# A change to a kernel

A Trainium2 kernel in raw Bass for eight cores. Each change is traced through the code before it is run; then its result is given, and at the end why.

## The inputs

From the reference program:

~~~python
D_MODEL = 1024
BATCH = 1
SEQ = 1024
DEPTH = 1
DN_HEADS = 8
DN_HEAD_DIM = 128
DN_WIDTH = DN_HEADS * DN_HEAD_DIM
DN_CONV = 4
DN_CHUNK = 64
SB_HEADS = 8
SB_HEAD_DIM = 128
SB_WIDTH = SB_HEADS * SB_HEAD_DIM
SB_BLOCK = 128
D_FF = 2816
FFN_CONV = 3
EPS = 1e-6
DN_QKV_END = 3 * DN_WIDTH
DN_A_END = DN_QKV_END + DN_HEADS
DN_B_END = DN_A_END + DN_HEADS
DN_G_END = DN_B_END + DN_WIDTH
SB_QKV_END = DN_G_END + 3 * SB_WIDTH
IN_WIDTH = SB_QKV_END + 2 * D_MODEL
SPLIT_IDX = (DN_QKV_END, DN_A_END, DN_B_END, DN_G_END, SB_QKV_END)
kernel_name = 'hybrid_gdn_stickbreak_convffn'
_drawn_inputs = setup_inputs
def setup_inputs(seed: int = 0) -> dict:
    key = jax.random.key(seed)
    ks = jax.random.split(key, 20)
    L = DEPTH
    nrm = lambda k, shape, fan_in: jax.random.normal(k, shape, jnp.float32) * (fan_in ** -0.5)
    gain = lambda k, shape: 1.0 + 0.02 * jax.random.normal(k, shape, jnp.float32)
    x = jax.random.normal(ks[0], (BATCH, SEQ, D_MODEL), jnp.float32)
    norm1_w = gain(ks[1], (L, D_MODEL))
    w_in = nrm(ks[2], (L, D_MODEL, IN_WIDTH), D_MODEL)
    dn_conv_w = nrm(ks[3], (L, DN_CONV, 3 * DN_WIDTH), DN_CONV)
    dn_A_log = jnp.log(jax.random.uniform(ks[4], (L, DN_HEADS), jnp.float32, 1.0, 16.0))
    dt = jnp.exp(jax.random.uniform(ks[5], (L, DN_HEADS), jnp.float32, np.log(1e-3), np.log(1e-1)))
    dn_dt_bias = dt + jnp.log(-jnp.expm1(-dt))
    dn_norm_w = gain(ks[6], (L, DN_HEAD_DIM))
    w_proj_dn = nrm(ks[7], (L, DN_WIDTH, D_MODEL), DN_WIDTH)
    w_proj_sb = nrm(ks[8], (L, SB_WIDTH, D_MODEL), SB_WIDTH)
    w_out = nrm(ks[9], (L, D_MODEL, D_MODEL), D_MODEL)
    norm2_w = gain(ks[10], (L, D_MODEL))
    ffn_w_up = nrm(ks[11], (L, D_MODEL, 2 * D_FF), D_MODEL)
    ffn_conv_w = nrm(ks[12], (L, FFN_CONV, 2 * D_FF), FFN_CONV)
    ffn_w_down = nrm(ks[13], (L, D_FF, D_MODEL), D_FF)
    norm_f_w = gain(ks[14], (D_MODEL,))
    return {'x': x, 'norm1_w': norm1_w, 'w_in': w_in, 'dn_conv_w': dn_conv_w,
            'dn_A_log': dn_A_log, 'dn_dt_bias': dn_dt_bias, 'dn_norm_w': dn_norm_w,
            'w_proj_dn': w_proj_dn, 'w_proj_sb': w_proj_sb, 'w_out': w_out,
            'norm2_w': norm2_w, 'ffn_w_up': ffn_w_up, 'ffn_conv_w': ffn_conv_w,
            'ffn_w_down': ffn_w_down, 'norm_f_w': norm_f_w}
def setup_inputs(seed=0):
    import zlib
    import numpy as np
    out = dict(_drawn_inputs(seed))
    spreads = {}
    factors = {'norm1_w': 3.724, 'dn_norm_w': 8.0, 'norm2_w': 12.62, 'norm_f_w': 8.264}
    for name, (base, spread) in spreads.items():
        noise = np.random.default_rng([zlib.crc32(name.encode()), seed]).standard_normal(out[name].shape)
        drawn = base * np.exp(spread * noise) if base else spread * noise
        out[name] = __import__('jax').numpy.asarray(drawn.astype(out[name].dtype))
    for name, factor in factors.items():
        out[name] = (out[name] * factor).astype(out[name].dtype)
    return out
~~~

## The kernel

This version passes the check below. Parts that the changes do not touch are left out, as marked.

~~~python
from contextlib import ExitStack
import numpy as np
import concourse.bass as bass
from concourse import mybir
P = 128
CORES = 8
F32 = mybir.dt.float32
F32R = mybir.dt.float32r
BF16 = mybir.dt.bfloat16
ALU = mybir.AluOpType
ACT = mybir.ActivationFunctionType
EPS = 1e-6
BIG = 1e30
HEADS = 8
HALF = 512
LEVELS = 7
FFN_TAPS = 3
DN_TAPS = 4
HALO = FFN_TAPS - 1
OWN = P + HALO
QOWN = OWN + DN_TAPS - 1
# ... lines 22 to 25 left out
CHUNK_SLOT = LEVEL_SLOT + 2 * (LEVELS - 1)
# ... lines 27 to 29 left out
DN_V, DN_K, SB_V, SB_K = range(4)
DN_Q, DN_G, SB_Q = range(3)
BIG_UNITS, OWN_UNITS = 4, 3
OWN_RING = 3
# ... lines 34 to 42 left out
PART_SLOT = [t for t, parts in enumerate(PARTS_IN_SLOT) for _ in range(parts)]
# ... lines 44 to 47 left out
def delta_steps():
    pe = ["k0", "k1", "q", "gk0", "gk1", "gq", "v0", "v1", "kk0", "kk1", "qk", "y0", "y1"]
    act = ["sqk", "lnk", "sqq", "lnq", "rk", "ck", "kd0", "kd1", "eg", "eD", "eT", "vb0", "vb1"]
    dve = ["gk", "gc", "gq", "nb", "D0", "D1", "T", "L0", "L1", "at", "cq", "y0", "y1"]
    pool = [f"C{level}" for level in range(LEVELS)]
    for level in range(1, LEVELS):
        pe += [f"P{level}", f"X{level}", f"Y{level}"]
        act += [f"P{level}", f"K{level}"]
        dve += [f"X{level}", f"Y{level}"]
# ... lines 57 to 65 left out
SCANS = 4
# ... lines 67 to 76 left out
def build(nc, x_t, norm1, w_frame, w_own, w_ab, conv, a_log, dt_bias, dn_norm, w_tail, norm2,
          ffn_conv, norm_f, out):
    KB, T = x_t.shape[1], x_t.shape[2]
    D = KB * P
    TB = T // P
    FB = ffn_conv.shape[1] // 2
    SCALE = float(P) ** -0.5
    OWN_FIRST = T - OWN
    HKEYS = T - P
# ... lines 86 to 90 left out
    DOWN_RING = 3
    DOWN_LAG = 2
    whole = ExitStack()
    with whole:
        def sem(name):
            return whole.enter_context(nc.semaphore(name))
        def sb(name, shape, dt=F32, ctx=whole):
            return ctx.enter_context(nc.sbuf_tensor(name, shape, dt))
        identf, ones = sb("identf", [P, P]), sb("ones", [P, P])
        identb = sb("identb", [P, P], BF16)
        eps, eps_q = sb("eps", [P, 1]), sb("eps_q", [P, 1])
        n1_own = sb("n1_own", [P, KB, QOWN])
        x_own = sb("x_own", [P, KB, OWN])
        rstd_rows = sb("rstd_rows", [P, T])
        o_dn, o_sb = sb("o_dn", [P, HEADS, OWN]), sb("o_sb", [P, HEADS, OWN])
        w_raw = [sb(f"w_raw{i}", [P, KB, P]) for i in (0, 1)]
        w_hi = [sb(f"w_hi{i}", [P, KB, P], F32R) for i in (0, 1)]
        w_lo = [sb(f"w_lo{i}", [P, KB, P], F32R) for i in (0, 1)]
        wo = [sb(f"wo{i}", [P, KB, P]) for i in range(OWN_RING)]
        scratch = sb("scratch", [P, KB, T])
# ... lines 111 to 117 stand in the diff
        sv = sb("sv", [P, TB, P])
        keep, beta = C1, X
        aT = sb("aT", [P, TB, OWN])
        hkeep, hbeta = C0[0:HALO, 0:HKEYS], Y2[0:HALO, 0:HKEYS]
        nq, eg = sb("nq", [P, 2 * P]), sb("eg", [P, 2 * P])
        cq, decT = sb("cq", [P, 2 * P]), sb("decT", [P, 2 * P])
        pre_q, sig_o = sb("pre_q", [P, QOWN]), sb("sig_o", [P, OWN])
        ng = [sb(f"ng{i}", [P, OWN]) for i in (0, 1)]
        nsq = [sb(f"nsq{i}", [P, OWN]) for i in (0, 1)]
        S, rr, vnew = sb("S", [P, P]), sb("rr", [P, P]), sb("vnew", [P, P])
        osq = sb("osq", [P, OWN])
        orow = osq
        sums, logs, rows = sb("sums", [P, 2, TB]), sb("logs", [P, 2, TB]), sb("rows", [P, 3, TB])
        inv = sb("inv", [P, TB])
        G, BETA, NBEG, EGL, EGLAST = range(5)
        tab = sb("tab", [P, HEADS, 5, TB])
        cwt = sb("cwt", [P, HEADS, 3, DN_TAPS])
        dnw = sb("dnw", [P, 1])
        tri, pos_mask, neg_mask = sb("tri", [P, P]), sb("pos_mask", [P, P]), sb("neg_mask", [P, P])
        z_mask = sb("z_mask", [P, P], BF16)
        level_mask = sb("level_mask", [P, LEVELS, P], BF16)
        psum = whole.enter_context(nc.psum_tensor("psum", [P, 8, HALF], F32))
        gemm_bank = [psum[:, 0, :], psum[:, 1, :]]
        z_bank = psum[:, 2:4, :].rearrange("p b n -> p (b n)")
        z_pair = [psum[:, 2, :], psum[:, 3, :]]
# ... lines 143 to 148 stand in the diff
        hi_split, lo_split = sem("hi_split"), sem("lo_split")
        gemm_halves, gemm_read = sem("gemm_halves"), sem("gemm_read")
        own_landed = [sem(f"own_landed{i}") for i in range(OWN_RING)]
        own_done, own_read = sem("own_done"), sem("own_read")
        conv_taps, sigmoids, silus = sem("conv_taps"), sem("sigmoids"), sem("silus")
        delta_products, delta_act = sem("delta_products"), sem("delta_act")
        delta_vec, delta_pool = sem("delta_vec"), sem("delta_pool")
        attn_products, attn_act = sem("attn_products"), sem("attn_act")
        attn_vec, attn_pool = sem("attn_vec"), sem("attn_pool")
        gates_done, x_rstd = sem("gates_done"), sem("x_rstd")
        def chunk(n):
            return slice(n * P, (n + 1) * P)
        def halves(i):
            return slice(i * HALF, (i + 1) * HALF)
        def unit(h, u):
            return BIG_UNITS * h + u
        def own_unit(h, u):
            return OWN_UNITS * h + u
        def head_of(h, u):
            head = h - 1 if u == SB_K else h
            return head if 0 <= head < HEADS else None
# ... lines 170 to 183 left out
        def split_lo(pool, U):
# ... lines 185 to 187 left out
            pool.tensor_tensor(w_lo[U % 2][:, :, :], w_raw[U % 2][:, :, :],
                               w_hi[U % 2][:, :, :].bitcast(F32), ALU.subtract).then_inc(lo_split, 1)
        def splits_at(h, t):
            made = []
            for u in range(BIG_UNITS):
                if head_of(h, u) is None:
                    continue
                U = unit(head_of(h, u), u) + 2
# ... lines 196 to 198 left out
        def own_products(pe, O, width, act_rows, ks=range(8)):
# ... lines 200 to 203 left out
            for k in ks:
                mm = pe.matmul(own_bank(O, width), wo[O % OWN_RING][:, k, :], act_rows[:, k, QOWN - width:QOWN],
                               start=(k == 0), stop=(k == KB - 1))
            if ks[-1] == KB - 1:
                mm.then_inc(own_done, 1)
# ... lines 209 to 215 left out
        def pe_project(pe, h, t, n1_hi, n1_lo, rows_wait=None, between=None):
            for (u, half, k), slot in zip(PARTS, PART_SLOT):
# ... lines 218 to 224 left out
                U = unit(head_of(h, u), u)
# ... lines 226 to 233 left out
                for j, (w, a) in enumerate(((w_hi, n1_hi), (w_hi, n1_lo), (w_lo, n1_hi))):
                    mm = pe.matmul(gemm_bank[half], w[U % 2][:, k, :], a[:, k, halves(half)],
                                   start=(k == 0 and j == 0), stop=(k == KB - 1 and j == 2))
                if k == KB - 1:
                    mm.then_inc(gemm_halves, 1)
                if between is not None:
                    between(u, KB * half + k)
        CONVOLVED = {DN_V: (nv, "v", 2), DN_K: (nk, "k", 1)}
        def act_project(act, h, t):
            for (u, half), done in HALF_DONE.items():
                if u in CONVOLVED and t == done + 5:
                    y, name, _ = CONVOLVED[u]
# ... lines 246 to 249 left out
            for u, done in OWN_DONE.items():
                O = own_unit(h, u)
# ... lines 252 to 265 left out
        def normed(v, dst, products, width, signal):
            v.tensor_tensor(dst, products, rstd_rows[:, T - width:T], ALU.mult).then_inc(signal, 1)
        def vec_project(v, h, t):
            for (u, half), done in HALF_DONE.items():
# ... lines 270 to 272 left out
                U = unit(head, u)
                v.wait_ge(gemm_halves, 2 * U + half + 1)
                if u in CONVOLVED:
                    if half == 0 and (h or u == DN_K):
                        v.wait_ge(conv_taps, step(h, CONVS, "v13") if u == DN_K else step(h - 1, CONVS, "k13"))
                    dst = pre[:, DN_TAPS - 1 + half * HALF:DN_TAPS - 1 + (half + 1) * HALF]
                else:
                    if head:
                        v.wait_ge(attn_products, step(head - 1, A_PE, "v1" if u == SB_V else "hz"))
                    dst = (nsv if u == SB_V else nsk)[:, halves(half)]
                if U == 0:
                    v.wait_ge(x_rstd, half + 1)
                v.tensor_tensor(dst, gemm_bank[half], rstd_rows[:, halves(half)], ALU.mult).then_inc(gemm_read, 1)
            for u, done in OWN_DONE.items():
                O = own_unit(h, u)
# ... lines 288 to 294 left out
                else:
                    if h >= 2:
                        used = (delta_vec, step(h - 2, D_DVE, "no")) if u == DN_G else \
# ... lines 298 to 300 left out
            for (u, half), first in CONV_START.items():
                y, name, row = CONVOLVED[u]
                j = t - first
                if not 0 <= j < DN_TAPS or h == HEADS:
                    continue
                U = unit(h, u)
                if j == 0:
                    v.wait_ge(gemm_read, 2 * U + half + 1)
                    if h and half == 0:
                        v.wait_ge(*((delta_products, step(h - 1, D_PE, "v1")) if u == DN_V else
                                    (delta_act, step(h - 1, D_ACT, "ck"))))
                at = DN_TAPS - 1 - j + half * HALF
                conv_tap(v, y[:, halves(half)], pre[:, at:at + HALF], cwt[:, h, row, :], j,
# ... lines 314 to 320 left out
        def pool_project(pool, h, t):
            for (u, half), first in CONV_START.items():
                y, name, _ = CONVOLVED[u]
                if t == first + 4:
                    pool.wait_ge(sigmoids, step(h, SILUS, f"{name}{half}"))
                    pool.tensor_tensor(y[:, halves(half)], y[:, halves(half)], sig[:, halves(half)],
                                       ALU.mult).then_inc(silus, 1)
            if t == Q_CONV + 4:
                pool.wait_ge(sigmoids, step(h, SILUS, "q"))
                pool.tensor_tensor(nq[:, O0:2 * P], nq[:, O0:2 * P], sig_o[:, :], ALU.mult).then_inc(silus, 1)
            if t == G_SIG:
                pool.wait_ge(sigmoids, step(h, SILUS, "g"))
                pool.tensor_tensor(ng[h % 2][:, :], ng[h % 2][:, :], sig_o[:, :], ALU.mult).then_inc(silus, 1)
        def first(n):
            return slice(n * P // 2, (n + 1) * P // 2)
        def second(n):
            return slice(T // 2 + n * P // 2, T // 2 + (n + 1) * P // 2)
        def to_next(tile, level, r, dst):
            s = 1 << level
            if level == LEVELS - 1:
                return tile.rearrange("p (n i) -> p n i", i=s), dst.rearrange("p (n r i) -> p n r i", r=2, i=s)[:, :, r, :]
            return (tile.rearrange("p (g q i) -> p g q i", q=2, i=s),
# ... lines 343 to 348 stand in the diff
            return None, None
        def chunk_at(t):
            if CHUNK_SLOT <= t < NORM_SLOT:
                return (t - CHUNK_SLOT) // 3, (t - CHUNK_SLOT) % 3
            return None, None
        OWN_COLS = {TB - 2: slice(O0, P), TB - 1: slice(P, 2 * P)}
        def pe_delta(pe, h, t):
            def turn(i, bank, src):
                for q in range(4):
                    tr = pe.transpose(bank[:, chunk(q)], src[:, chunk(4 * i + q)], identf[:, :])
                tr.then_inc(delta_products, 1)
            def as_rows(bank, table, chunks):
                for q, n in enumerate(chunks):
                    tr = pe.transpose(bank[:, chunk(q)], table[:, n:n + 1].to_broadcast([P, P]), identf[:, :])
                tr.then_inc(delta_products, 1)
            if t == 0:
                pe.wait_ge(silus, step(h, SILUS, "k1"))
                if h:
                    pe.wait_ge(attn_vec, step(h - 1, A_DVE, "ht"))
                    pe.wait_ge(attn_act, step(h - 1, A_ACT, "o"))
                for i in (0, 1):
                    turn(i, side_bank[i], nk)
            if t == 1:
                pe.wait_ge(silus, step(h, SILUS, "g"))
                if h:
                    pe.wait_ge(delta_vec, step(h - 1, D_DVE, "no"))
                    pe.wait_ge(delta_act, step(h - 1, D_ACT, "lno"))
                for q in (0, 1):
                    tr = pe.transpose(dbank[0][:, chunk(q)], nq[:, chunk(q)], identf[:, :])
                tr.then_inc(delta_products, 1)
            if t == 3:
                pe.wait_ge(delta_vec, step(h, D_DVE, "gk"))
# ... lines 381 to 383 left out
            if t == 5:
                pe.wait_ge(delta_vec, step(h, D_DVE, "gq"))
                as_rows(dbank[1], rows[:, 0, :], (TB - 2, TB - 1))
            if t == 6:
                for i in (0, 1):
                    pe.wait_ge(delta_act, step(h, D_ACT, f"kd{i}"))
                    turn(i, side_bank[i], nv)
            if t == 7:
                for i in (0, 1):
                    pe.wait_ge(delta_vec, step(h, D_DVE, f"D{i}"))
                    for q in range(4):
                        mm = pe.matmul(z_pair[i][:, chunk(q)], ck[:, chunk(4 * i + q)], ck[:, chunk(4 * i + q)],
                                       start=True, stop=True)
                    mm.then_inc(delta_products, 1)
            if t == 8:
                for n, cols in OWN_COLS.items():
                    mm = pe.matmul(dbank[0][:, 2 * P + cols.start:2 * P + cols.stop], ck[:, chunk(n)], nq[:, cols],
                                   start=True, stop=True)
                mm.then_inc(delta_products, 1)
            if t == 11:
                pe.wait_ge(delta_vec, step(h, D_DVE, "at"))
                pe.wait_ge(delta_act, step(h, D_ACT, "eg"))
                pe.wait_ge(delta_pool, step(h, D_POOL, "C0"))
                for i in (0, 1):
                    turn(i, dbank[i], C0)
            level, part = level_at(t)
            if part == 0:
                pe.wait_ge(delta_vec, step(h, D_DVE, f"Y{level - 1}" if level > 1 else "y1"))
                pe.wait_ge(delta_pool, step(h, D_POOL, f"C{level}"))
                if level > 1:
                    pe.wait_ge(delta_act, step(h, D_ACT, f"K{level - 1}"))
                y = Ys[(level - 1) % 2]
                for n in range(TB):
                    rows_, q = placed(n)
                    mm = pe.matmul(dbank[0][rows_, first(q)], Cs[level % 2][:, first(n)], y[:, second(n)], start=True, stop=True)
                mm.then_inc(delta_products, 1)
                for q in range(TB // 2):
                    tr = pe.transpose(dbank[1][:, chunk(q)], y[:, chunk(q)], identf[:, :])
                tr.then_inc(delta_products, 1)
# ... lines 423 to 430 stand in the diff
                pe.wait_ge(delta_vec, step(h, D_DVE, f"s{n - 1}" if n else "s_init"))
                pe.matmul(dbank[1][:, chunk(0)], ck[:, chunk(n)], S[:, :], start=True,
                          stop=True).then_inc(delta_products, 1)
            if part == 1:
                pe.wait_ge(delta_vec, step(h, D_DVE, f"r{n}"))
                if n == 0:
                    pe.wait_ge(delta_act, step(h, D_ACT, f"K{LEVELS - 1}"))
                pe.matmul(dbank[1][:, chunk(1)], Y[:, chunk(n)], rr[:, :], start=True,
                          stop=True).then_inc(delta_products, 1)
            if part == 2:
                pe.wait_ge(delta_act, step(h, D_ACT, f"vn{n}"))
                if n in OWN_COLS:
                    cols = OWN_COLS[n]
                    pe.matmul(dbank[0][:, cols], S[:, :], cq[:, cols], start=True, stop=False)
                    mm = pe.matmul(dbank[0][:, cols], vnew[:, :], decT[:, cols], start=False, stop=True)
                if n < TB - 1:
                    mm = pe.matmul(dbank[1][:, chunk(2)], kd[:, chunk(n)], vnew[:, :], start=True, stop=True)
                mm.then_inc(delta_products, 1)
            if t == NORM_SLOT + 1:
                pe.wait_ge(delta_act, step(h, D_ACT, "sqo"))
                pe.matmul(dbank[1][:, 0:OWN], ones[:, :], osq[:, :], start=True,
                          stop=True).then_inc(delta_products, 1)
        def act_delta(act, h, t):
            def out(dst, src, func=ACT.Copy, **kw):
                return act.activation(dst, src, func, **kw)
            def col(table, n):
                return tab[:, h, table, n:n + 1]
            if t == 0:
                act.wait_ge(delta_products, step(h, D_PE, "k1"))
                for n in range(TB):
                    last = out(X[:, chunk(n)], side_bank[n // 4][:, chunk(n % 4)], ACT.Square, accum_out=sums[:, 1, n:n + 1])
                last.then_inc(delta_act, 1)
                act.wait_ge(delta_act, step(h, D_ACT, "sqk"))
                out(logs[:, 1, :], sums[:, 1, :], ACT.Ln, bias=eps[:, :]).then_inc(delta_act, 1)
            if t == 1:
                act.wait_ge(delta_products, step(h, D_PE, "q"))
                for n in (0, 1):
                    last = out(eg[:, chunk(n)], dbank[0][:, chunk(n)], ACT.Square, accum_out=sums[:, 0, n:n + 1])
                last.then_inc(delta_act, 1)
                act.wait_ge(delta_act, step(h, D_ACT, "sqq"))
                out(logs[:, 0, 0:2], sums[:, 0, 0:2], ACT.Ln, bias=eps_q[:, :], scale=float(P)).then_inc(delta_act, 1)
                act.wait_ge(delta_act, step(h, D_ACT, "lnk"))
                out(inv[:, :], logs[:, 1, :], ACT.Exp, scale=-0.5).then_inc(delta_act, 1)
            if t == 3:
                out(ck[:, :], nk[:, :]).then_inc(delta_act, 1)
                act.wait_ge(delta_vec, step(h, D_DVE, "nb"))
                for i in (0, 1):
                    for q in range(4):
                        n = 4 * i + q
                        last = out(kd[:, chunk(n)], side_bank[i][:, chunk(q)], scale=col(EGL, n))
                    last.then_inc(delta_act, 1)
            if t == 5:
                act.wait_ge(delta_products, step(h, D_PE, "gq"))
                out(eg[:, O0:2 * P], dbank[1][:, O0:2 * P], ACT.Exp).then_inc(delta_act, 1)
                act.wait_ge(delta_vec, step(h, D_DVE, "D1"))
                out(dec, dec, ACT.Exp, scale=-1.0).then_inc(delta_act, 1)
            if t == 6:
                act.wait_ge(delta_vec, step(h, D_DVE, "T"))
                out(decT[:, O0:2 * P], decT[:, O0:2 * P], ACT.Exp).then_inc(delta_act, 1)
                for i in (0, 1):
                    act.wait_ge(delta_products, step(h, D_PE, f"v{i}"))
                    for q in range(4):
                        n = 4 * i + q
                        last = out(vb[:, chunk(n)], side_bank[i][:, chunk(q)], scale=col(BETA, n))
                    last.then_inc(delta_act, 1)
# ... lines 496 to 506 stand in the diff
            if part == 1:
                act.wait_ge(delta_products, step(h, D_PE, f"vn{n}"))
                out(vnew[:, :], dbank[1][:, chunk(1)]).then_inc(delta_act, 1)
            if t == NORM_SLOT:
                act.wait_ge(delta_products, step(h, D_PE, f"ds{TB - 1}"))
                out(osq[:, :], dbank[0][:, O0:2 * P], ACT.Square).then_inc(delta_act, 1)
            if t == NORM_SLOT + 1:
                act.wait_ge(delta_products, step(h, D_PE, "ss"))
                out(orow[:, :], dbank[1][:, 0:OWN], ACT.Ln, bias=eps[:, :], scale=1.0 / P).then_inc(delta_act, 1)
                act.wait_ge(delta_act, step(h, D_ACT, "lno"))
                out(orow[:, :], orow[:, :], ACT.Exp, scale=-0.5).then_inc(delta_act, 1)
        def vec_delta(v, h, t):
            def col(table, n):
                return tab[:, h, table, n:n + 1]
            def with_norm(row, log, factor, chunks):
                v.scalar_tensor_tensor(out=rows[:, row, chunks], in0=log, scalar=factor,
                                       in1=tab[:, h, G, chunks], op0=ALU.mult, op1=ALU.add).then_inc(delta_vec, 1)
            if t == 1:
                v.wait_ge(delta_act, step(h, D_ACT, "lnk"))
                with_norm(1, logs[:, 1, :], 0.5, slice(0, TB))
                with_norm(2, logs[:, 1, :], -0.5, slice(0, TB))
            if t == 2:
                v.wait_ge(delta_act, step(h, D_ACT, "lnq"))
                with_norm(0, logs[:, 0, 0:2], -0.5, slice(TB - 2, TB))
                v.wait_ge(delta_act, step(h, D_ACT, "rk"))
                v.tensor_tensor(tab[:, h, NBEG:EGL + 1, :], tab[:, h, NBEG:EGL + 1, :],
                                inv[:, :].unsqueeze(1).to_broadcast([P, 2, TB]), ALU.mult).then_inc(delta_vec, 1)
            if t == 3:
                for i in (0, 1):
                    v.wait_ge(delta_products, step(h, D_PE, f"gk{i}"))
                    if i == 0:
                        v.wait_ge(delta_vec, step(h, D_DVE, "gc"))
                    for q in range(4):
                        n = 4 * i + q
                        last = v.scalar_tensor_tensor(out=dec[:, chunk(n)], in0=z_pair[i][:, chunk(q)],
                                                      scalar=rows[:, 2, n:n + 1], in1=pos_mask[:, :],
                                                      op0=ALU.subtract, op1=ALU.max)
                    last.then_inc(delta_vec, 1)
            if t == 5:
                v.wait_ge(delta_act, step(h, D_ACT, "eg"))
                for n, cols in OWN_COLS.items():
                    last = v.scalar_tensor_tensor(out=decT[:, cols], in0=dbank[1][:, cols], scalar=rows[:, 1, n:n + 1],
                                                  in1=neg_mask[:, P - (cols.stop - cols.start):P],
                                                  op0=ALU.subtract, op1=ALU.min)
                last.then_inc(delta_vec, 1)
            if t == 8:
                v.wait_ge(delta_act, step(h, D_ACT, "eD"))
                for i in (0, 1):
                    v.wait_ge(delta_products, step(h, D_PE, f"kk{i}"))
                    for q in range(4):
                        n = 4 * i + q
                        last = v.scalar_tensor_tensor(out=dec[:, chunk(n)], in0=z_pair[i][:, chunk(q)], scalar=col(BETA, n),
                                                      in1=dec[:, chunk(n)], op0=ALU.mult, op1=ALU.mult)
                    last.then_inc(delta_vec, 1)
            if t == 9:
                v.wait_ge(delta_act, step(h, D_ACT, "eT"))
                v.wait_ge(delta_products, step(h, D_PE, "qk"))
                v.tensor_tensor(decT[:, O0:2 * P], dbank[0][:, 2 * P + O0:4 * P], decT[:, O0:2 * P],
                                ALU.mult).then_inc(delta_vec, 1)
                v.tensor_tensor(cq[:, O0:2 * P], nq[:, O0:2 * P], eg[:, O0:2 * P], ALU.mult).then_inc(delta_vec, 1)
            if t == 11:
                for i in (0, 1):
                    v.wait_ge(delta_products, step(h, D_PE, f"y{i}"))
                    v.tensor_tensor(Y.rearrange("p (r n b s) -> p n b r s", r=2, n=TB, s=2)[:, 4 * i:4 * i + 4],
                                    identf[:, :].rearrange("p (b r s) -> p b r s", r=2, s=2).unsqueeze(1)
                                    .to_broadcast([P, TB // 2, P // 4, 2, 2]),
                                    dbank[i].rearrange("p (n b r s) -> p n b r s", n=TB // 2, r=2, s=2),
                                    ALU.subtract).then_inc(delta_vec, 1)
            level, part = level_at(t)
            if part == 0:
                v.wait_ge(delta_products, step(h, D_PE, f"X{level}"))
# ... lines 578 to 584 stand in the diff
            if part == 0:
                if n == 0:
                    v.memset(S[:, :], 0.0).then_inc(delta_vec, 1)
                v.wait_ge(delta_products, step(h, D_PE, f"ks{n}"))
                v.scalar_tensor_tensor(out=rr[:, :], in0=dbank[1][:, chunk(0)], scalar=col(NBEG, n),
                                       in1=vb[:, chunk(n)], op0=ALU.mult, op1=ALU.add).then_inc(delta_vec, 1)
            if part == 2 and n < TB - 1:
                v.wait_ge(delta_products, step(h, D_PE, f"ds{n}"))
                v.scalar_tensor_tensor(out=S[:, :], in0=S[:, :], scalar=col(EGLAST, n),
                                       in1=dbank[1][:, chunk(2)], op0=ALU.mult, op1=ALU.add).then_inc(delta_vec, 1)
            if t == NORM_SLOT + 1:
                v.wait_ge(delta_act, step(h, D_ACT, "sqo"))
                v.scalar_tensor_tensor(out=o_dn[:, h, :], in0=dbank[0][:, O0:2 * P], scalar=dnw[:, :],
                                       in1=ng[h % 2][:, :], op0=ALU.mult, op1=ALU.mult).then_inc(delta_vec, 1)
                v.wait_ge(delta_vec, step(h, D_DVE, "no"))
                v.wait_ge(delta_act, step(h, D_ACT, "ero"))
                v.tensor_tensor(o_dn[:, h, :], o_dn[:, h, :], orow[:, :], ALU.mult).then_inc(delta_vec, 1)
        def pool_delta(pool, h, t):
            slot = [8, 8, 11] + [LEVEL_SLOT + 2 * n - 5 for n in range(3, LEVELS)]
            for level in [n for n in range(LEVELS) if slot[n] == t]:
                if level == 0:
                    pool.wait_ge(delta_vec, step(h, D_DVE, "L1"))
                elif level == 2:
                    pool.wait_ge(delta_products, step(h, D_PE, "y1"))
                elif level > 2:
                    pool.wait_ge(delta_products, step(h, D_PE, f"P{level - 2}"))
                if level == 0:
                    pool.tensor_tensor(C0.rearrange("p (n c) -> p n c", n=TB), dec.rearrange("p (n c) -> p n c", n=TB),
                                       level_mask[:, 0, :].unsqueeze(1).to_broadcast([P, TB, P]),
                                       ALU.mult).then_inc(delta_pool, 1)
                else:
                    nb = P >> (level + 1)
                    mask = (level_mask[:, level, :].rearrange("p (b r s) -> p b r s", b=nb, r=2)[:, :, 0, :]
                            .unsqueeze(1).to_broadcast([P, TB, nb, 1 << level]))
                    pool.tensor_tensor(Cs[level % 2][:, 0:T // 2].rearrange("p (n b s) -> p n b s", n=TB, b=nb),
                                       dec.rearrange("p (n b r s) -> p n b r s", n=TB, b=nb, r=2)[:, :, :, 0, :],
# ... lines 621 to 624 left out
        def pe_attn(pe, h, t):
            if t == V_SLOT:
                pe.wait_ge(gemm_read, 2 * unit(h, SB_V) + 2)
                pe.wait_ge(delta_vec, step(h, D_DVE, "L1"))
                for i in (0, 1):
                    for q in range(4):
                        tr = pe.transpose(z_pair[i][:, chunk(q)], nsv[:, chunk(4 * i + q)], identf[:, :])
                    tr.then_inc(attn_products, 1)
            if t == Z_SLOT:
# ... lines 634 to 638 left out
                pe.matmul(z_bank[:, T - P:T], identb[:, :], z_mask[:, :], start=False, stop=True,
                          skip_group_check=True).then_inc(attn_products, 1)
            if t == Z_SLOT + 4:
                pe.wait_ge(attn_act, step(h, A_ACT, "beta0"))
                for i in (0, 1):
                    hi = min(HKEYS, (i + 1) * HALF)
                    pe.matmul(z_bank[0:HALO, i * HALF:hi], nsq[h % 2][:, 0:HALO], nsk[:, i * HALF:hi], start=True, stop=True)
                pe.matmul(z_bank[0:HALO, HKEYS - P:HKEYS], identb[:, O0:P], z_mask[:, :], start=False, stop=True,
                          skip_group_check=True).then_inc(attn_products, 1)
            for r, slot in SHARES_TURN.items():
                if t == slot:
                    pe.wait_ge(attn_pool, step(h, A_POOL, f"a{r}"))
                    for j in range(4 * r, 4 * r + 4):
                        tr = pe.transpose(side_bank[r][:, chunk(j % 4)], beta[:, chunk(j)], identf[:, :])
                    tr.then_inc(attn_products, 1)
            if t == HALO_SLOT + 8:
                pe.wait_ge(attn_pool, step(h, A_POOL, "ha"))
                pe.wait_ge(attn_act, step(h, A_ACT, "t0"))
                for j in range(HB):
                    tr = pe.transpose(t_bank[:, HALO * j:HALO * (j + 1)], hbeta[:, chunk(j)], identf[0:HALO, 0:HALO])
                tr.then_inc(attn_products, 1)
            if t == HALO_SLOT + 10:
                pe.wait_ge(attn_vec, step(h, A_DVE, "ht"))
                for j in range(TB):
                    mm = pe.matmul(ao_bank[:, 0:OWN], sv[:, j, :], aT[:, j, :], start=(j == 0), stop=(j == TB - 1))
                mm.then_inc(attn_products, 1)
# ... lines 665 to 688 left out
        def vec_attn(v, h, t):
            def scan(k, i, names):
                w = k.shape[-1] // SCANS
                first = (SCANS - 1 - i) * w
                stop = first - 1 if first else None
                piece = k[:, first + w - 1:stop:-1]
                if i:
                    v.wait_ge(attn_vec, step(h, A_DVE, f"{names}{i - 1}"))
                v.tensor_tensor_scan(piece, piece, piece, k[:, first + w:first + w + 1] if i else 1.0,
# ... lines 698 to 708 left out
        def pool_attn(pool, h, t):
            def shares(k, b, first, last):
                pool.tensor_tensor(b[:, first:last], b[:, first:last], k[:, first + 1:last + 1], ALU.mult).then_inc(attn_pool, 1)
            for r, done in ((1, SCANS // 2), (0, SCANS)):
                if t == Z_SLOT + done + 1 - r:
                    pool.wait_ge(attn_act, step(h, A_ACT, f"beta{r}"))
                    pool.wait_ge(attn_vec, step(h, A_DVE, f"scan{done - 1}"))
                    shares(keep, beta, r * HALF, min((r + 1) * HALF, T - 1))
# ... lines 717 to 720 left out
        LAST_SLOTS = HALF_DONE[SB_K, 1] + 2
# ... lines 722 to 724 left out
        with frame_ctx:
            n1_hi = sb("n1_hi", [P, KB, T], F32R, frame_ctx)
            n1_lo = sb("n1_lo", [P, KB, T], F32R, frame_ctx)
# ... lines 728 to 730 left out
            AB = 2 * HEADS
# ... lines 732 to 737 left out
            ab = nsk[:, 320:448].rearrange("p (c n) -> p c n", n=TB)
            ab_bank, sum_bank = psum[:, 4, 0:TB * 2 * AB], psum[:, 5, 0:P]
            AB_TURN = HALF_DONE[DN_K, 1] + 2
            SUMS_SLOT = AB_TURN + 6
            ab_sides = ab_bank.rearrange("p (n r c) -> p r c n", n=TB, r=2)
# ... lines 743 to 747 left out
            ab_sum, tab_act, tab_dve, pads = sem("ab_sum"), sem("tab_act"), sem("tab_dve"), sem("pads")
            def squares(k):
                return square_rows[k % 4][:, halves(k // 4)]
            with nc.Block() as block:
                @block.sync
                def _(sp):
# ... lines 754 to 767 left out
                    sp.dma_start(x_own[:, :, :], x_t[:, :, OWN_FIRST:T]).then_inc(x_own_in, 16)
# ... lines 769 to 780 left out
                def _(pool):
# ... lines 782 to 815 left out
                    for level in range(LEVELS):
                        s = 1 << level
                        m = level_mask[:, level, :].rearrange("p (b r) -> p b r", r=2 * s)
# ... lines 819 to 836 left out
                def _(pe):
                    pe.wait_ge(masks, 5)
                    def sum_squares(j):
                        half, pair = j // 4, j % 4
                        pe.wait_ge(x_sum, j + 1)
                        for n in range(4):
                            mm = pe.matmul(dbank[half][:, 2 * n:2 * n + 2], squares(2 * pair + 1)[:, chunk(n)], ones[:, 0:2],
                                           start=(pair == 0 and n == 0), stop=(pair == 3 and n == 3), skip_group_check=True)
                        mm.then_inc(x_ss, 1)
                    def token_factors(half):
                        pe.wait_ge(x_inv, half + 1)
                        for n in range(4):
                            tr = pe.transpose(z_pair[half][:, chunk(n)],
# ... lines 850 to 852 left out
                    def between(u, i):
# ... lines 854 to 867 left out
                        mm = pe.matmul(side_bank[half][0:AB, :], wab_parts[:, k, 0:AB], n1_lo[:, k, halves(half)],
                                       start=False, stop=(k == KB - 1))
                        if k == KB - 1:
                            mm.then_inc(ab_sum, 1)
                    def rows_wait(pe, half, k):
                        pe.wait_ge(n_lo, KB * half + k + 1)
                    for t in range(SLOTS):
                        pe_project(pe, 0, t, n1_hi, n1_lo, rows_wait, between)
                        if t == AB_TURN:
                            pe.wait_ge(ab_read, 2)
                            for n in range(TB):
                                tr = pe.transpose(ab_bank[:, 2 * AB * n:2 * AB * (n + 1)], ab_rows[:, chunk(n)],
# ... lines 880 to 895 left out
                def _(act):
# ... lines 897 to 905 left out
                    def roots(half):
                        act.wait_ge(x_ss, 4 * half + 4)
                        act.activation(std[:, 4 * half:4 * half + 4],
                                       dbank[half][:, 0:8].rearrange("p (n c) -> p n c", c=2)[:, :, 0], ACT.Sqrt,
# ... lines 910 to 939 left out
                        act.activation(tab[:, :, EGL, :], t1, ACT.Exp).then_inc(tab_act, 1)
                        act.activation(tab[:, :, EGLAST, :],
                                       sum_bank[:, 64:128].rearrange("p (h n) -> p h n", h=HEADS),
                                       ACT.Exp).then_inc(tab_act, 1)
                        act.activation(tab[:, :, BETA, :], ab[:, HEADS:, :], ACT.Sigmoid).then_inc(tab_act, 1)
                    for t in range(SLOTS):
                        act_project(act, 0, t)
                        for U in splits_at(0, t):
                            split_hi(act, U)
                        if t == AB_TURN + 1:
                            softplus()
                        if t == SUMS_SLOT + 1:
                            decays()
                    for h in range(HEADS):
                        for t in range(first_slots(h)):
                            act_attn(act, h, t)
                            act_delta(act, h, t)
                            if h < HEADS - 1:
                                act_project(act, h + 1, t)
                            for U in splits_at(h + 1, t):
                                split_hi(act, U)
# ... lines 961 to 967 stand in the diff
                        v.scalar_tensor_tensor(out=n1_lo[:, k, halves(half)], in0=xs[k][:, halves(half)], scalar=n1w[:, k:k + 1],
                                               in1=n1_hi[:, k, halves(half)].bitcast(F32), op0=ALU.mult,
                                               op1=ALU.subtract).then_inc(n_lo, 1)
                    def add_squares(j):
                        k = 2 * (j % 4) + 1
                        v.wait_ge(x_sq_act, j + 1)
                        v.wait_ge(x_sq_pool, j + 1)
                        v.tensor_tensor(squares(k), squares(k), squares(k - 1), ALU.add).then_inc(x_sum, 1)
                    def factors(half):
                        v.wait_ge(x_std, half + 1)
                        v.reciprocal(rstd[:, 4 * half:4 * half + 4], std[:, 4 * half:4 * half + 4]).then_inc(x_inv, 1)
                    split_lo(v, 0)
                    v.wait_ge(c_norm, 16)
                    for i in range(2 * KB):
                        low_part(i // KB, i % KB)
                        if i % 2 and i >= 3:
                            add_squares(i // 2 - 1)
                        if i == KB + 5:
                            factors(0)
                    add_squares(KB - 1)
                    v.wait_ge(tab_act, TAB_ACT["whigh"])
                    v.tensor_tensor(wab_parts[:, :, AB:2 * AB], wab, wab_parts[:, :, 0:AB].bitcast(F32),
                                    ALU.subtract).then_inc(tab_dve, 1)
                    v.memset(pre[:, 0:DN_TAPS - 1], 0.0).then_inc(pads, 1)
                    v.wait_ge(c_small, 16 * 5)
                    def decay_steps():
# ... lines 994 to 998 left out
                        v.tensor_tensor(y_ab, ab[:, 0:HEADS, :], dt_b.unsqueeze(2).to_broadcast([P, HEADS, TB]),
# ... lines 1000 to 1008 left out
                        v.scalar_tensor_tensor(out=gstep.rearrange("p (h n) -> p h n", h=HEADS), in0=y_ab, scalar=-1.0,
                                               in1=ea.unsqueeze(2).to_broadcast([P, HEADS, TB]), op0=ALU.mult,
                                               op1=ALU.mult).then_inc(tab_dve, 1)
                    def decay_sums():
# ... lines 1013 to 1015 left out
                        v.tensor_tensor(t1, sum_bank[:, 64:128].rearrange("p (h n) -> p h n", h=HEADS),
                                        tab[:, :, G, :], ALU.subtract).then_inc(tab_dve, 1)
                    for t in range(SLOTS):
# ... lines 1019 to 1026 left out
                        if t == HALF_DONE[DN_V, 1] + 1:
                            v.tensor_tensor(n1_own[:, :, :], scratch[:, :, T - QOWN:T],
# ... lines 1029 to 1043 left out
        with tail_ctx:
# ... lines 1045 to 1050 left out
            def carve(*shape):
                size = int(np.prod(shape))
                first, place[0] = place[0], place[0] + size
                view = flat[:, first:first + size]
# ... lines 1055 to 1058 left out
            a_ffn = [carve(P) for _ in range(DOWN_RING)]
            upre = [carve(OWN) for _ in range(4)]
            cv = [carve(P) for _ in range(4)]
# ... lines 1062 to 1069 left out
            down_bank = psum[:, 6:8, :].rearrange("p b n -> p (b n)")
# ... lines 1071 to 1087 left out
            def gate_steps(t):
                steps, slots = GATES * KB, MERGE_SLOT - LAST_SLOTS
                first, last = (max(0, min(steps, steps * (u - LAST_SLOTS) // slots)) for u in (t, t + 1))
                blocks_k = [divmod(i, KB) for i in range(first, last)]
# ... lines 1092 to 1101 left out
            def tail_bank(q):
                return psum[:, q % 2, :]
            with nc.Block() as block:
                @block.sync
                def _(sp):
# ... lines 1107 to 1129 left out
                def _(pool):
# ... lines 1131 to 1133 left out
                    for f in range(FB):
# ... lines 1135 to 1137 left out
                        pool.tensor_tensor(d_lo[f % DOWN_RING][:, :, :], landed(pool, down_unit(f)), d_hi[f % DOWN_RING][:, :, :].bitcast(F32),
                                           ALU.subtract).then_inc(down_lo, 1)
                        pool.wait_ge(a_high, f + 1)
                        pool.tensor_tensor(a_lo[f % DOWN_RING][:, :], a_ffn[f % DOWN_RING], a_hi[f % DOWN_RING][:, :].bitcast(F32),
                                           ALU.subtract).then_inc(a_low, 1)
                @block.tensor
                def _(pe):
                    def tail_unit(q, src, ks=range(KB), r=None):
# ... lines 1146 to 1148 left out
                        for k in ks:
                            mm = pe.matmul(tail_bank(q)[:, 0:OWN], w[:, k, :], src[:, k, :], start=(k == 0), stop=(k == KB - 1))
                        if ks[-1] == KB - 1:
                            mm.then_inc(tail_units, 1)
                    def down(f):
                        terms = ((a_hi, d_hi, a_high, down_hi), (a_hi, d_lo, a_high, down_lo), (a_lo, d_hi, a_low, down_hi))
                        for j, (a, w, a_made, w_made) in enumerate(terms):
# ... lines 1156 to 1158 left out
                            for i in (0, 1):
                                mm = pe.matmul(dbank[i], a[f % DOWN_RING][:, :], columns[:, halves(i)], start=(f == 0 and j == 0),
                                               stop=(f == FB - 1 and j == len(terms) - 1))
                        mm.then_inc(down_done, 1)
                    def residual():
                        for m in range(KB):
                            pe.matmul(dbank[m // 4][:, chunk(m % 4)], x_own[:, m, HALO:OWN], identf[:, :], start=False, stop=False)
# ... lines 1166 to 1181 left out
                    pe.wait_ge(delta_vec, step(HEADS - 1, D_DVE, "fo"))
# ... lines 1183 to 1188 left out
                    def sum_squares(i, width, bank):
                        pe.wait_ge(sq_done, i + 1)
                        pe.matmul(bank[:, 0:width], ones[:, :], sq2[i % 2][:, 0:width], start=(i % KB == 0),
                                  stop=(i % KB == KB - 1)).then_inc(sq_summed, 1)
                    for i in range(KB):
                        sum_squares(i, OWN, psum[:, 2, :])
# ... lines 1195 to 1204 left out
                def _(act):
                    def square(i, src, width):
                        if i >= 2:
                            act.wait_ge(sq_summed, i - 1)
                        act.activation(sq2[i % 2][:, 0:width], src, ACT.Square).then_inc(sq_done, 1)
# ... lines 1210 to 1220 left out
                    act.activation(rstd2, psum[:, 2, 0:OWN], ACT.Sqrt, bias=eps[:, :], scale=1.0 / D).then_inc(f_std, 1)
# ... lines 1222 to 1235 left out
                def _(v):
# ... lines 1237 to 1293 left out
                    for i in (0, 1):
                        v.scalar_tensor_tensor(out=x2[:, halves(i)], in0=dbank[i], scalar=rstdf, in1=nfw[:, halves(i)],
                                               op0=ALU.mult, op1=ALU.mult).then_inc(finals, 1)
def kernel(**inputs):
# ... lines 1298 to 1304 left out
    for core in range(CORES):
# ... lines 1306 to 1308 left out
        x_t = np.ascontiguousarray(frame.T.reshape(width // P, P, tokens).transpose(1, 0, 2))
# ... lines 1310 to 1317 left out
    for core in range(CORES):
        y[0, core * P:(core + 1) * P] = np.asarray(results.results[core]["out"])
    return y
def layout(a):
# ... lines 1322 to 1324 left out
    def columns(v):
        return np.ascontiguousarray(v.reshape(-1, P).T)
# ... lines 1327 to 1356 left out
~~~

## The check

Each version is built for the chip and then run in the instruction-level simulator with its race detector on. The run must end, and the outputs must be finite and agree with the reference within bounds. A version can fail by a data race, a semaphore race, a deadlock, NaN or inf, wrong values, a read of memory that it has not written, or a refusal by the build. The simulator fills memory that was never written with NaN and refuses most reads of bytes that still belong to an earlier tile. The race detector takes semaphore waits and drains, with what follows from them, as order. Queue order serves between TensorE's matmuls and transposes, except in the row-tile case below; on another engine it does not order a compute instruction's write after an earlier compute instruction's read, whatever the distance. It also counts as data races, when nothing orders them, two engines on one PSUM bank and 32-partition quadrant, reads included; two matmuls from different row tiles of one tiling mode into one bank and quadrant; and two Pool instructions in which different Q7 cores both read or both write the same 16 partitions, the cores being counted from each operand's start partition. A wait on an engine's compute instruction covers its earlier compute instructions. Most reads of SBUF or PSUM bytes last written under another tensor's name are refused, padding included.

## Change 1, to the kernel above

~~~diff
--- before.py
+++ after.py
@@ -111,7 +111,7 @@
         xs = [scratch[:, i, :] for i in range(KB)]
         X, Y, Y2, C0, C1, dec, vb, kd = xs
         Cs, Ys = [C0, C1], [Y, Y2]
-        R = sb("R", [P, T // 2])
+        R = sb("R", [P, T // 4])
         ck, nk, nv, sig = (sb(n, [P, T]) for n in ("ck", "nk", "nv", "sig"))
         pre = sb("pre", [P, DN_TAPS - 1 + T])
         nsk, nsv = sb("nsk", [P, T]), sb("nsv", [P, T])
@@ -143,6 +143,7 @@
         t_bank, ao_bank = psum[:, 4, :], psum[:, 5, :]
         side_bank = [t_bank, ao_bank]
         dbank = [psum[:, 6, :], psum[:, 7, :]]
+        changes = psum[:, 6:8, :].rearrange("p b n -> p (b n)")[:, HALF // 2:HALF // 2 + HALF]
         def own_bank(O, width):
             return (z_pair if O < OWN_UNITS * HEADS else gemm_bank)[O % 2][:, 0:width]
         raw_landed = [sem(f"raw_landed{i}") for i in (0, 1)]
@@ -343,6 +344,7 @@
                     dst.rearrange("p (q g r i) -> p g q r i", q=2, r=2, i=s)[:, :, :, r, :])
         def placed(n):
             return slice(n % 2 * P // 2, (n % 2 + 1) * P // 2), n // 2
+        CHANGE_ORDER = (0, 5, 2, 7, 1, 4, 3, 6)
         def level_at(t):
             if LEVEL_SLOT <= t < CHUNK_SLOT:
                 return 1 + (t - LEVEL_SLOT) // 2, (t - LEVEL_SLOT) % 2
@@ -423,8 +425,9 @@
             if part == 1:
                 pe.wait_ge(delta_act, step(h, D_ACT, f"P{level}"))
                 pe.wait_ge(delta_vec, step(h, D_DVE, f"X{level}"))
-                for q in range(TB // 2):
-                    mm = pe.matmul(dbank[1][:, chunk(q)], X[:, chunk(q)], R[:, chunk(q)], start=True, stop=True)
+                for n in CHANGE_ORDER:
+                    rows_, q = placed(n)
+                    mm = pe.matmul(changes[:, first(n)], X[rows_, chunk(q)], R[rows_, first(q)], start=True, stop=True)
                 mm.then_inc(delta_products, 1)
             n, part = chunk_at(t)
             if part == 0:
@@ -496,11 +499,7 @@
             level, part = level_at(t)
             if part == 0:
                 act.wait_ge(delta_products, step(h, D_PE, f"P{level}"))
-                for g in (0, 1):
-                    rows_ = placed(g)[0]
-                    last = out(R[rows_, :].rearrange("p (q g i) -> p q g i", g=2, i=P // 2)[:, :, g, :],
-                               dbank[0][rows_, 0:T // 4].rearrange("p (q i) -> p q i", i=P // 2))
-                last.then_inc(delta_act, 1)
+                out(R[:, :], dbank[0][:, 0:T // 4]).then_inc(delta_act, 1)
                 kept, there = to_next(Ys[(level - 1) % 2][:, 0:T // 2], level, 0, Ys[level % 2])
                 out(there, kept).then_inc(delta_act, 1)
             n, part = chunk_at(t)
@@ -578,7 +577,7 @@
                 v.tensor_copy(X[:, 0:T // 2], dbank[1]).then_inc(delta_vec, 1)
             if part == 1:
                 v.wait_ge(delta_products, step(h, D_PE, f"Y{level}"))
-                change, there = to_next(dbank[1], level, 1, Ys[level % 2])
+                change, there = to_next(changes, level, 1, Ys[level % 2])
                 old, _ = to_next(Ys[(level - 1) % 2][:, T // 2:T], level, 1, Ys[level % 2])
                 v.tensor_tensor(there, old, change, ALU.subtract).then_inc(delta_vec, 1)
             n, part = chunk_at(t)
@@ -961,7 +960,6 @@
                 @block.vector
                 def _(v):
                     v.memset(nq[:, 0:O0], 0.0).then_inc(pads, 1)
-                    v.memset(R[:, :], 0.0).then_inc(pads, 1)
                     v.memset(aT[:, TB - 1, 0:HALO], 0.0).then_inc(pads, 1)
                     def low_part(half, k):
                         v.wait_ge(n_hi, KB * half + k + 1)
~~~

### Trace

1. Hunks in order.
   - `R` shrinks from `[P, T // 2]` to `[P, T // 4]`, that is [128, 256] fp32.
   - `changes` is a new PSUM view: banks 6 and 7 flattened, columns 256 to 767.
   - `CHANGE_ORDER = (0, 5, 2, 7, 1, 4, 3, 6)` is added.
   - `pe_delta` part 1: four full matmuls into bank 7 become eight matmuls with 64-partition operands into `changes`.
   - `act_delta` part 0: two block copies into `R` become one copy of `dbank[0][:, 0:T // 4]`.
   - `vec_delta` part 1: reads `changes` instead of `dbank[1]`.
   - Vector prologue: the `R` memset and its `pads` increment go.

2. Does the smaller `R` hold everything? T = 1024, so it has 256 columns. PE reads `R[rows_, first(q)]` with q = n // 2 in 0..3, so the last slice is 192:256. The shrink frees 1024 bytes per partition, so space is no concern, and no printed read goes beyond column 255.

3. Is every byte of `R` written before its first read? Part 0 writes `dbank[0][rows_, first(q)]`. n = 0 gives partitions 0:64, columns 0:64; n = 1 gives 64:128, columns 0:64; n = 7 gives 64:128, columns 192:256. All 128 partitions of the 256 columns are therefore filled. ACT waits for `P{level}`, copies all of them, and increments `delta_act`. PE waits `step(h, D_ACT, f"P{level}")` before part 1. The zeros of the memset served only the off-diagonal blocks of the old 128-wide operand, and these no longer exist.

4. Do the step counts still agree? PE part 1 still makes one increment, on its last matmul. ACT makes one increment for `P` and one for `K`, as before. DVE makes one for `X` and one for `Y`. These totals agree with `delta_steps`.

5. `pads` loses one increment. Three printed increments remain: `nq`, `aT`, `pre`. Could a wait need four? No printed line waits on `pads`; some prologue lines are left out. The consumers shown have other cover. The first convolution tap waits on `gemm_read`, a later DVE increment that covers the `pre` memset. PE's reads of `nq` and `aT` come behind later DVE steps. The deciding lines, if there are any, are left out, so the verdict does not rest on them.

6. Is the arithmetic the same? `X[:, chunk(q)]` holds the transpose of 128 columns of `y`, so partitions 0:64 belong to chunk 2q and 64:128 to chunk 2q+1. For n = 5, `placed(5)` gives partitions 64:128 and q = 2. The product is X[64:128, 256:384] transposed times R[64:128, 128:192], a [128, 64] result. Formerly this was the g = 1 half of block q = 2, at columns 320:384; now `first(5)` is 320:384 of `changes`. The 512-column layout is unchanged, so `to_next(changes, ...)` pairs the same elements for level 1, a middle level 3 and level 6. Values agree.

7. Operands: lhsT and rhs start at the same partition, 0 or 64, both 64 high. The output starts at partition 0 and covers 128. Each output is 256 bytes inside one bank: n = 3 ends at flat column 512, the end of bank 6, and n = 4 starts at bank 7 column 0. They are legal fp32 matmuls, in 64-row tiles.

8. Does `start=True` damage a neighbour? It clears bits over a whole bank, not data. Each matmul is its own finished group, so no partial sum is lost.

9. Do other engines meet these banks? Bank 6 is read by ACT for `R`; PE waits for that step. Bank 7's transposes are read by DVE for `X`; PE waits `X{level}`. DVE reads both banks for `Y` after PE's increment, and the next part 0 waits for `Y{level - 1}`. At level 6 the chunk stage writes bank 7 only after `s_init`, a DVE step following `Y6`. The `K` copy reads and writes SBUF only. Cross-engine accesses are ordered.

10. Now PE against itself. The old part 1 had K = 128 everywhere. Part 0 writes half the partitions, but its operands span all 128 rows, so it makes column tiles only. The new part 1 has two row tiles: A (partitions 0:64, n even) and B (64:128, n odd). With banks:
   - n=0: A, bank 6, columns 256:320
   - n=5: B, bank 7, columns 64:128
   - n=2: A, bank 6, columns 384:448
   - n=7: B, bank 7, columns 192:256
   - n=1: B, bank 6, columns 320:384
   - n=4: A, bank 7, columns 0:64
   - n=3: B, bank 6, columns 448:512
   - n=6: A, bank 7, columns 128:192

11. Does the order keep the tiles apart? In every neighbouring pair the banks differ, except none: 0/5, 5/2, 2/7, 7/1, 1/4, 4/3, 3/6 are 6/7, 7/6, 6/7, 7/6, 6/7, 7/6, 6/7. Yet bank 6 receives A's n = 0, 2 and then B's n = 1, 3, and bank 7 receives B's n = 5, 7 and then A's n = 4, 6. Every output covers all four quadrants, so n = 2 and n = 1 share bank 6 in each.

12. What orders n = 2 before n = 1? The loop has no wait; the only increment follows it: `mm.then_inc(delta_products, 1)`. The one matmul between them, n = 7, is in tile B. It queues before n = 1 in that tile but does not wait for A. The Trainium skill's PSUM page states that different row tiles may not access one bank at once and that software must synchronise them; disjoint columns do not help. It does report matmuls completing in program order, but the check denies queue order across row tiles. The pair 7 and 4 in bank 7 is open likewise.

13. The open pair is reached at level 1 of head 0 on every core, after passing prologue work, and recurs at each level. The `pads` count is an unseen possibility only. Values, shapes, bounds and cross-engine order all close. The forecast is a data race between matmuls of different row tiles in banks 6 and 7, with some doubt over whether the interleaving is judged sufficient separation.

Verdict before the run: it fails with a data race (chance of passing: 17 in 100).

### Result

The version failed with a data race.

~~~text
PsumBankConflict: PSUM bank conflict (core 0): PE WRITE(psum) and the earlier PE WRITE(psum) both use PSUM bank 6, partitions 0-31, and nothing orders them: the earlier instruction is PE instruction #385 and engine PE is only synchronized with PE instructions through #371. PSUM collision: two Tensor Engine matmuls from different row tiles (stationary operands at SBUF partitions 0 and 64, tiling mode 64x128) write the same PSUM bank quadrant (partitions 0-127 and 0-127) without ordering. The PE array runs different row tiles of one tiling mode concurrently; on trn2 this is NRT error 1004 (PSUM_COLLISION) at 4 or more fp32 columns per matmul and silently wrong sums at 1-2 columns.
Prior Instruction I-1120 :  PE Matmult out=[dt.float32@psum_set+3456:[[4096, 128], [1, 64]]] in=[dt.float32@R_set+64:[[256, 64], [1, 64]], dt.float32@scratch_set+128:[[8192, 64], [1, 128]]] start_tensor_calc=True stop_tensor_calc=True tile_size=(64, 128) tile_position=(0, 0) 
Current Instruction I-1122 :  PE Matmult out=[dt.float32@psum_set+3392:[[4096, 128], [1, 64]]] in=[dt.float32@R_set+16384:[[256, 64], [1, 64]], dt.float32@scratch_set+524288:[[8192, 64], [1, 128]]] start_tensor_calc=True stop_tensor_calc=True tile_size=(64, 128) tile_position=(64, 0) 
~~~

## Trying a fix

Step 12 found it: I-1120 is `n = 2` (tile_position (0, 0), bank 6 column 384), I-1122 is `n = 1` (tile_position (64, 0), column 320). Both banks swap row tiles between 7 and 1 in `CHANGE_ORDER`, so one completion wait there orders both.

~~~diff
--- before.py
+++ after.py
@@ -155,4 +155,5 @@
         delta_products, delta_act = sem("delta_products"), sem("delta_act")
         delta_vec, delta_pool = sem("delta_vec"), sem("delta_pool")
+        change_tiles = sem("change_tiles")
         attn_products, attn_act = sem("attn_products"), sem("attn_act")
         attn_vec, attn_pool = sem("attn_vec"), sem("attn_pool")
@@ -428,5 +429,9 @@
                 for n in CHANGE_ORDER:
                     rows_, q = placed(n)
+                    if n == 1:
+                        pe.wait_ge(change_tiles, (LEVELS - 1) * h + level)
                     mm = pe.matmul(changes[:, first(n)], X[rows_, chunk(q)], R[rows_, first(q)], start=True, stop=True)
+                    if n == 7:
+                        mm.then_inc(change_tiles, 1)
                 mm.then_inc(delta_products, 1)
             n, part = chunk_at(t)
~~~

The increment on `n = 7` covers the earlier 0, 5 and 2, so 1, 4, 3 and 6 start after both tiles finish. The new semaphore gains one count per level, six per head, exactly what `(LEVELS - 1) * h + level` awaits, and leaves the `delta_products` counts alone. The next level is already held by the wait for `Y`. Remaining risks are the semaphore budget and a left-out wait on the fourth `pads` increment; both seem small. Chance of passing: 88 in 100.

The patched version passed the check.

The run confirms that one wait between the halves orders the two row tiles in both banks; the patched version was not run on a chip. It cures the fault: n = 1, 4, 3 and 6 start after the first four have completed. It gives up overlap between the halves, and `n = 1` also waits for `n = 7`, which is in its own tile. The forecast's fourth `pads` wait was a guess at left-out lines; none stopped this run.

## Why change 1 failed

The rule, given by the message and the Trainium skill's PSUM page, is that matmuls from different row tiles of one tiling mode may not write one bank and quadrant unordered. Before change 1 the 128-row operands, which needed the zeros in `R`, protected these lines: there was a single row tile.

A chip could be harmed too: for row tiles that overlap in one bank the skill measured error 1004 at 4 or more fp32 columns, and these matmuls have 64. Whether n = 2 and n = 1 would overlap there with n = 7 between them is not shown.

The trace in hindsight. Steps 10 to 12 decided it. The result settles the closing doubt of step 13: alternating the banks and placing one matmul between does not count as order. Step 5 rested partly on left-out lines for `pads`; the patched version still omits the `R` memset and passes, so the lost increment broke no check. The second pair, 7 and 4 in bank 7, was not reported, since the run stopped earlier.

To carry over. When a full-height matmul is split into operands at partitions 0 and 64, list row tile and PSUM bank for each product: within an unsynchronised group of one tiling mode each bank and quadrant must belong to one row tile, whatever the columns or the issue order.
